# A change to a kernel

A Trainium2 kernel in raw Bass. Each change is traced through the code before it is run; then its result is given, and at the end why.

## The inputs

From the reference program:

~~~python
D_MODEL = 1024
BATCH = 1
SEQ = 512
DEPTH = 2
MEM_LEN = 256
ROPE_THETA = 10000.0
EPS = 1e-6
Q_BLOCK = 128
MAX_POS_OFFSET = 4096
DIFF_HEADS = 8
DIFF_HEAD_DIM = 64
DIFF_V_DIM = 2 * DIFF_HEAD_DIM
DIFF_QK_W = DIFF_HEADS * 2 * DIFF_HEAD_DIM
DIFF_V_W = DIFF_HEADS * DIFF_V_DIM
MLA_HEADS = 8
MLA_Q_LORA = 384
MLA_KV_LORA = 256
MLA_NOPE_DIM = 64
MLA_ROPE_DIM = 32
MLA_V_DIM = 64
MLA_QK_DIM = MLA_NOPE_DIM + MLA_ROPE_DIM
MLA_V_W = MLA_HEADS * MLA_V_DIM
CROSS_HEADS = 4
CROSS_HEAD_DIM = 128
CROSS_W = CROSS_HEADS * CROSS_HEAD_DIM
N_BRANCHES = 3
D_FF = 4 * D_MODEL
IN_SIZES = (DIFF_QK_W, DIFF_QK_W, DIFF_V_W, MLA_Q_LORA, MLA_KV_LORA + MLA_ROPE_DIM, CROSS_W, N_BRANCHES * D_MODEL)
IN_WIDTH = sum(IN_SIZES)
D_MIX = D_MODEL
W_GROUP = D_MIX // 4
HEAD_DIM = 64
ROT_DIM = HEAD_DIM // 4
ROPE_THETA_2 = 500000.0
DSA_HEADS = W_GROUP // HEAD_DIM
IDX_HEADS = 8
IDX_DIM = 32
IDX_ROT = IDX_DIM // 4
DSA_TOPK = 256
NSA_HEADS = W_GROUP // HEAD_DIM
CMP_LEN = 32
def setup_inputs(seed=0):
    out = dict(first_inputs(seed))
    for name, value in second_inputs(seed + 1).items():
        if name != "x":
            out[name + "_2"] = value
    return out
def setup_inputs(seed=0):
    import zlib
    import numpy as np
    out = dict(_drawn_inputs(seed))
    spreads = {}
    factors = {'g_mix': 4.753,
     'b_gate': 8.0,
     'diff_q_gain': 8.0,
     'diff_k_gain': 7.863,
     'diff_lambda': 3.702,
     'diff_out_gain': 7.744,
     'mla_qa_gain': 8.0,
     'mla_kva_gain': 8.0,
     'mla_q_gain': 8.0,
     'mla_k_gain': 8.0,
     'mem_gain': 8.0,
     'cross_q_gain': 8.0,
     'cross_k_gain': 8.0,
     'g_mlp': 2.876,
     'pe_cmp_2': 64.0,
     'norm_w_2': 4.89,
     'w_cmp_k_2': 8.0,
     'w_cmp_v_2': 3.893,
     'pool_scale_2': 8.0}
    for name, (base, spread) in spreads.items():
        noise = np.random.default_rng([zlib.crc32(name.encode()), seed]).standard_normal(out[name].shape)
        drawn = base * np.exp(spread * noise) if base else spread * noise
        out[name] = __import__('jax').numpy.asarray(drawn.astype(out[name].dtype))
    for name, factor in factors.items():
        out[name] = (out[name] * factor).astype(out[name].dtype)
    return out
~~~

## The kernel

This version passes the check below. Parts that the changes do not touch are left out, as marked.

~~~python
from contextlib import ExitStack
import math
import numpy as np
import concourse.bass as bass
from concourse import mybir
F32 = mybir.dt.float32
BF16 = mybir.dt.bfloat16
F32R = mybir.dt.float32r
I32 = mybir.dt.int32
ALU = mybir.AluOpType
ACT = mybir.ActivationFunctionType
AX = mybir.AxisListType
P = 128
SEQ, D, DEPTH, MEM = 512, 1024, 2, 256
TT = SEQ // P
KC = D // P
W512 = 512
EPS = 1e-6
NEG = -1e30
MARK = -3e38
DH, DHD = 8, 64
MH, MQK, MNOPE, MROPE, MV = 8, 96, 64, 32, 64
QLORA, KVLORA = 384, 256
CH, CHD = 4, 128
FF = 4 * D
C_DQ, C_DV, C_LAT, C_XQ, C_GATE = 0, 2048, 3072, 3744, 4256
LATW = QLORA + KVLORA + MROPE
HD2, IH, ID, TOPK = 64, 8, 32, 128
NCMP, CLEN, CSTR = 31, 32, 16
ROT, IROT = 16, 8
A_Q, A_K, A_V, A_QI, A_KI, A_WI = 0, 256, 320, 384, 640, 672
A_W = 680
Z_AGATE, Z_B, Z_BGATE, Z_C = 680, 936, 1588, 1844
B_Q, B_KC, B_VC, B_KS, B_VS, B_KW, B_VW, B_G = 0, 256, 320, 384, 448, 512, 576, 640
B_W = 652
SLOTS = 4
PARTS = 2
def per_slab(g):
    return 2 if g["cols"][1] == W512 // 2 and g["chunks"] % 2 == 0 else 1
def slabs_of(groups):
    return [(name, k) for name, g in groups.items() if g.get("w") is not None for k in range(0, g["chunks"], per_slab(g))]
class Order:
    def __init__(self, groups):
        self.groups = groups
        self.names = list(groups)
        hosts = [n for n in self.names if "inside" not in groups[n]]
        self.half = {n: k % 2 for k, n in enumerate(hosts)}
        self.half |= {n: 1 - self.half[groups[n]["inside"]] for n in self.names if n not in self.half}
    def index(self, name):
        return self.names.index(name)
    def emptied(self, name):
        upto = self.names[:self.index(name) + 1]
        return (sum(self.groups[n]["by"] == "act" for n in upto),
                sum(self.groups[n]["by"] == "dve" for n in upto))
def program(nc, io, out):
    ctx = ExitStack()
    with ctx:
        def sb(name, shape, dt=F32):
            return ctx.enter_context(nc.sbuf_tensor(name, shape, dt))
        def sem(name):
            return ctx.enter_context(nc.semaphore(name))
# ... lines 62 to 69 left out
            "parts": sb("weight_parts", [P, PARTS, 2, W512], F32R),
# ... lines 71 to 86 left out
        for name, where, at, chunks, width in (("memt", "arena_at", 0, KC, MEM), ("ot", "arena_at", 0, 16, SEQ),
                                               ("ut", "arena_at", 0, 16, SEQ), ("latt", "outs_at", 0, 5, SEQ),
                                               ("mrg", "outs_at", 0, KC, SEQ)):
# ... lines 90 to 92 left out
        m["ps"] = ctx.enter_context(nc.psum_tensor("ps", [P, 8, W512], F32))
# ... lines 94 to 109 left out
def prologue(nc, io, m, loaded, x_landed, angles, sines):
# ... lines 111 to 121 left out
    MAGIC = 1.5 * 2 ** 23
    PI = float(np.nextafter(np.float32(math.pi), np.float32(0)))
    with nc.Block() as block:
        @block.sync
        def _(sp):
            sp.dma_start(m["ident"][:], io["c_ident"]).then_inc(loaded, 16)
            sp.dma_start(masks, io["c_masks"]).then_inc(loaded, 16)
            sp.dma_start(freq, io["c_freq"].partition_broadcast(P)).then_inc(loaded, 16)
            with nc.allow_non_contiguous_dma("positions, four bytes each"):
                sp.dma_start(pos_i, io["positions"].rearrange("a (t p) -> p (a t)", p=P)).then_inc(loaded, 16)
            for t in range(2, TT):
                sp.dma_start(m["x"][:, t, :], io["x"][0, t * P:(t + 1) * P, :]).then_inc(x_landed, 16)
        @block.vector
        def _(dve):
# ... lines 136 to 147 left out
            for k, shift in ((0, 0.25), (1, 0.0)):
# ... lines 149 to 154 left out
                v.drain()
                for i, c in enumerate((C1, C2, C3)):
                    v.scalar_tensor_tensor(r, turns, -c, ang if i == 0 else r, ALU.mult, ALU.add)
                    v.drain()
# ... lines 159 to 165 left out
        def _(act):
            for t in range(2):
                act.dma_start(m["x"][:, t, :], io["x"][0, t * P:(t + 1) * P, :]).then_inc(x_landed, 16)
            act.wait_ge(x_landed, 16 * TT)
            for t in range(TT):
                nc.scalar.activation(view(m["arena"], t * D, D), m["x"][:, t, :], ACT.Square, accum_out=m["x_squares"][:, 0, t:t + 1])
            act.wait_ge(angles, 1)
            nc.scalar.activation(rope[:], red, ACT.Sin)
            nc.scalar.drain().then_inc(sines, 1)
LAYER_SEMS = (
    "slab_high", "slab_split",
    "parts_free",
    "high_written",
    "banks_full",
    "act_emptied", "dve_emptied",
    "squares", "squares_used",
    "mean_squares", "roots",
    "small_loaded", "mem_loaded", "lam_dots", "lam_exps",
    "mem_normed", "h_normed", "cross_normed", "latent_normed", "diff_roped", "mla_roped",
    "outs_ready", "gated", "merging_done", "merged_high", "merged",
    "scores", "maxed", "exped", "scaled", "turned", "turned_copied", "weighted", "finished",
    "index_scores", "index_relu", "index_added",
    "a_ready", "b_ready", "blocks_ready", "cmp_done", "cmp_ready", "chosen", "feature_done", "pooled",
    "w_small", "left_turned", "left_split", "h_normed_act", "row_scaled", "row_squares", "x_added", "pool_mixed", "mla_scales",
)
class Layer:
    def __init__(self, nc, m, s, groups, layer):
        self.nc, self.m, self.s, self.groups, self.layer = nc, m, s, groups, layer
        self.order = Order(groups)
        self.slabs = slabs_of(groups)
        self.slab_at = {key: n for n, key in enumerate(self.slabs)}
        self.last = [None, None]
        self.highs = 0
        self.high_by_act = ()
        self.first_wait = {}
    def banks(self, name):
        k = self.order.half[name]
        return self.m["ps"][:, 4 * k:4 * k + 4, :]
    def load_slabs(self, sp):
        for n, (name, k) in enumerate(self.slabs):
            g = self.groups[name]
            if n >= SLOTS:
                sp.wait_ge(self.s["slab_split"], n - SLOTS + 1)
            c0, width = g["cols"]
            r0, per = g.get("row0", 0) + k * P, per_slab(g)
            src = g["w"][bass.ds(self.layer, 1), r0:r0 + per * P, c0:c0 + width]
            sp.dma_start(self.m["ring"][:, n % SLOTS, 0:per * width].rearrange("p (k n) -> p k n", k=per),
                         src.rearrange("a (k p) n -> p (a k) n", p=P)).then_inc(self.s["slab_landed"][n % SLOTS], 16)
    def parts_of(self, n):
        g = self.groups[self.slabs[n][0]]
        width = g["cols"][1] * per_slab(g)
        return (self.m["ring"][:, n % SLOTS, 0:width],) + tuple(self.m["parts"][:, n % PARTS, j, 0:width] for j in range(2))
    def wait_slab(self, eng, n):
        eng.wait_ge(self.s["slab_landed"][n % SLOTS], 16 * (n // SLOTS + 1))
        if n >= PARTS:
            old, k_old = self.slabs[n - PARTS]
            last_of = lambda x: self.groups[x]["chunks"] - per_slab(self.groups[x])
            if k_old == last_of(old):
                eng.wait_ge(self.s["banks_full"], self.order.index(old) + 1)
            else:
                eng.wait_ge(self.s["parts_free"], sum(c < last_of(x) for x, c in self.slabs[:n - PARTS + 1]))
    def split_slabs(self, pool, between=None):
        for n, (name, k) in enumerate(self.slabs):
            if between and k == 0 and name in between:
                between[name]()
            raw, high, low = self.parts_of(n)
            if n not in self.high_by_act:
                self.wait_slab(pool, n)
                self.nc.gpsimd.tensor_tensor(high, raw, self.m["zero"][:].broadcast_to([P, raw.shape[1]]),
                                             ALU.add).then_inc(self.s["slab_high"], 1)
            pool.wait_ge(self.s["slab_high"], n + 1)
            self.nc.gpsimd.tensor_tensor(low, raw, high.bitcast(F32), ALU.subtract).then_inc(self.s["slab_split"], 1)
    def write_slab_highs(self, act, numbers):
        for n in numbers:
            raw, high, _ = self.parts_of(n)
            self.wait_slab(act, n)
            act.wait_ge(self.s["slab_high"], n)
            self.nc.scalar.activation(high, raw, ACT.Copy).then_inc(self.s["slab_high"], 1)
    def emptied(self, eng, name):
        a, d = self.order.emptied(name)
        if a:
            eng.wait_ge(self.s["act_emptied"], a)
        if d:
            eng.wait_ge(self.s["dve_emptied"], d)
    def begin(self, pe, name):
        half = self.order.half[name]
        if self.last[half]:
            self.emptied(pe, self.last[half])
        self.last[half] = name
        if half in self.first_wait:
            pe.wait_ge(*self.first_wait.pop(half))
    def attend(self, pe, A, lo, hi, before_turns=None, projection=None, finished=None):
# ... lines 258 to 260 left out
            def scores():
                self.emptied(pe, first)
                A.scores(lo)
                A.scores(lo + 1)
            self.project(pe, *before_turns, {4: scores})
        else:
            self.emptied(pe, first)
        parts = [(0, A.scores), (3, A.turn), (4, A.weight)]
        for i in range(lo, hi + 1):
            A.round(i, lo, hi, parts, ahead)
            if i == lo:
                self.emptied(pe, max(self.last, key=self.order.index))
        self.first_wait = {0: (self.s["exped"], hi), 1: (self.s["finished"], finished or hi)}
        tail = [lambda i=i: A.round(i, lo, hi, parts) for i in (hi + 1, hi + 2, hi + 3)]
        if projection:
            self.project(pe, *projection, {1 + k: f for k, f in enumerate(tail)})
        else:
            for f in tail:
                f()
    def project(self, pe, name, act, before=None):
        self.begin(pe, name)
        g, banks, parts = self.groups[name], self.banks(name), self.m["parts"]
        width, chunks, at = g["cols"][1], g["chunks"], g.get("at", 0)
        per = per_slab(g)
        for k in range(0, chunks, per):
            n = self.slab_at[name, k]
            if before and k in before:
                before[k]()
            tiles = g.get("tiles", TT) if g["major"] == "token" else width // P
            for i, (a, b) in enumerate(((0, 0), (1, 0), (0, 1))):
                if i != 1:
                    pe.wait_ge(self.s["slab_split" if b else "slab_high"], n + 1)
                for j in range(per):
                    w, h = parts[:, n % PARTS, b, j * width:(j + 1) * width], act[a][:, at + k + j, :]
                    ends = dict(start=k + j == 0 and i == 0, stop=k + j == chunks - 1 and i == 2)
                    for t in range(tiles):
                        cut = slice(t * P, (t + 1) * P)
                        if g["major"] == "token":
                            last = self.nc.tensor.matmul(banks[:, t, 0:width], h[:, cut], w, **ends)
                        else:
                            last = self.nc.tensor.matmul(banks[:, t, :], w[:, cut], h, **ends)
            last.then_inc(self.s["banks_full" if k + per == chunks else "parts_free"], 1)
    def turn(self, pe, name, tiles, per_bank=W512):
        self.begin(pe, name)
        banks = self.banks(name)
        for bank, col, src in tiles:
            width = src.shape[1]
            dst = banks[0:width, bank, col:col + P]
            if width == P:
                last = self.nc.tensor.transpose(dst, src, self.m["ident"][:])
            else:
                last = self.nc.tensor.matmul(dst, src, self.m["ident"][:], start=True, stop=True)
        last.then_inc(self.s["banks_full"], 1)
    def turn_rows(self, pe, names, rows, normed):
        for name in names:
            self.begin(pe, name)
        for t, (signal, count) in enumerate(normed):
            pe.wait_ge(self.s[signal], count)
            for k, name in enumerate(names):
                for c in range(4):
                    src = rows[:, t, (4 * k + c) * P:(4 * k + c + 1) * P]
                    last = pe.transpose(self.banks(name)[:, c, t * P:(t + 1) * P], src, self.m["ident"][:])
                if t == TT - 1:
                    last.then_inc(self.s["banks_full"], 1)
    def add_scaled(self, dve, name, half, scale):
        v, x = self.nc.vector, self.m["x"]
        self.full(dve, name)
        for t in range(TT):
            cols = x[:, t, half * W512:(half + 1) * W512]
            last = v.scalar_tensor_tensor(cols, self.banks(name)[:, t, :], scale[:, t:t + 1], cols, ALU.mult, ALU.add)
        last.then_inc(self.s["dve_emptied"], 1)
    def add_left(self, dve, name, junk, scale=None):
        v, x, sq = self.nc.vector, self.m["x"], self.m["x_squares"]
        if scale is not None:
            self.add_scaled(dve, name, 0, scale)
        else:
            self.full(dve, name)
            v.tensor_tensor(x[:, :, 0:W512], self.banks(name), x[:, :, 0:W512], ALU.add).then_inc(self.s["dve_emptied"], 1)
        v.drain()
        for t in range(TT):
            cols = x[:, t, 0:W512]
            v.scalar_tensor_tensor(junk[:, t, 0:W512], cols, 1.0, cols, ALU.mult, ALU.mult, accum_out=sq[:, 0, t:t + 1])
    def add_right(self, dve, name, times, scale=None):
        v, x = self.nc.vector, self.m["x"]
        self.full(dve, name)
        for t in range(TT):
            cols = x[:, t, W512:]
            if scale is None:
                v.tensor_tensor(cols, self.banks(name)[:, t, :], cols, ALU.add).then_inc(self.s["x_added"], 1)
            else:
                v.scalar_tensor_tensor(cols, self.banks(name)[:, t, :], scale[:, t:t + 1], cols,
                                       ALU.mult, ALU.add).then_inc(self.s["x_added"], 1)
        v.drain().then_inc(self.s["dve_emptied"], 1)
        dve.wait_ge(self.s["row_squares"], times)
    def square_right(self, act, times, junk):
        x, sq = self.m["x"], self.m["x_squares"]
        for t in range(TT):
            act.wait_ge(self.s["x_added"], TT * (times - 1) + t + 1)
            last = self.nc.scalar.activation(junk[:, t, W512:], x[:, t, W512:], ACT.Square, accum_out=sq[:, 1, t:t + 1])
        last.then_inc(self.s["row_squares"], 1)
    def row_scales(self, dve, stat):
        v, sq = self.nc.vector, self.m["x_squares"]
        v.tensor_tensor(stat, sq[:, 0, :], sq[:, 1, :], ALU.add)
        v.drain()
        v.tensor_scalar(stat, stat, 1.0 / D, EPS, ALU.mult, ALU.add).then_inc(self.s["mean_squares"], 1)
    def norm_even(self, dve, stat, roots, rows, dst):
        v = self.nc.vector
        dve.wait_ge(self.s["roots"], roots)
        v.reciprocal(stat, stat).then_inc(self.s["row_scaled"], 1)
        v.drain()
        for t in range(0, TT, 2):
            v.tensor_scalar(dst[:, t, :], rows[:, t, :], stat[:, t:t + 1], None, ALU.mult).then_inc(self.s["h_normed"], 1)
    def norm_odd(self, act, stat, times, rows, dst):
        act.wait_ge(self.s["row_scaled"], times)
        for t in range(1, TT, 2):
            self.nc.scalar.activation(dst[:, t, :], rows[:, t, :], ACT.Copy, scale=stat[:, t:t + 1]).then_inc(self.s["h_normed_act"], 1)
    def full(self, eng, name):
        eng.wait_ge(self.s["banks_full"], self.order.index(name) + 1)
    def write_high(self, name, pieces):
        self.full(self.nc.scalar, name)
        for high, low, src, gain in pieces:
            self.nc.scalar.activation(high, src, ACT.Copy, scale=gain).then_inc(self.s["high_written"], 1)
    def write_low(self, name, pieces, per_bank=1):
        for i, (high, low, src, gain) in enumerate(pieces):
            if i % per_bank == 0:
                self.highs += per_bank
                self.nc.vector.wait_ge(self.s["high_written"], self.highs)
            last = self.nc.vector.scalar_tensor_tensor(low, src, gain, high.bitcast(F32), ALU.mult, ALU.subtract)
        last.then_inc(self.s["dve_emptied"], 1)
class Attention:
    def __init__(self, nc, m, s, units):
        self.nc, self.m, self.s, self.units = nc, m, s, units
    def round(self, i, lo, hi, parts, ahead=0):
        for lag, step in parts:
            if lo + (0 if lag else ahead) <= i - lag < hi:
                step(i - lag)
    def steps(self, lo, hi, *parts, between=None, ahead=0):
        for i in range(lo, hi + max(lag for lag, _ in parts)):
            self.round(i, lo, hi, parts, ahead)
            if between and i in between:
                between[i]()
# ... lines 402 to 416 left out
    def turn(self, u):
        pe, a = self.nc.tensor, self.units[u]
        if "joined" in a:
            pe.wait_ge(self.s["scaled"], a["scaled"])
            pe.wait_ge(self.s["turned_copied"], u - 1)
            for kb in range(0, a["n"], P):
                last = pe.transpose(self.m["ps"][:, 4 + u % 2, kb:kb + P], self.m["probs"][:, u % 3, 0, kb:kb + P], self.m["ident"][:])
            last.then_inc(self.s["turned"], 1)
            return
        if "scaled" in a:
            pe.wait_ge(self.s["scaled"], a["scaled"])
        else:
            pe.wait_ge(self.s["exped"], u + 1)
        if u >= 1:
            pe.wait_ge(self.s["turned_copied"], u)
        for j in range(2):
            for kb in range(0, a["n"], P):
                src = self.m["probs"][:, u % 3, j, kb:min(kb + P, a["n"])]
                width = src.shape[1]
                dst = self.m["ps"][0:width, 4 + j, kb:kb + P]
                if width == P:
                    last = pe.transpose(dst, src, self.m["ident"][:])
                else:
                    last = pe.matmul(dst, src, self.m["ident"][:], start=True, stop=True)
        last.then_inc(self.s["turned"], 1)
# ... lines 442 to 463 left out
    def weight_by_columns(self, u, blocks, rows):
        pe, a = self.nc.tensor, self.units[u]
        if a["room"]:
            pe.wait_ge(self.s["finished"], a["room"])
        for kb in range(blocks):
            for j in range(2):
                last = pe.matmul(self.m["ps"][64 * j:64 * (j + 1), a["bank"], a["i"] * P:(a["i"] + 1) * P],
                                 a["v"][j](kb), self.m["probs_t"][0:rows, u % 2, j, kb * P:(kb + 1) * P],
                                 start=a["first"] and kb == 0, stop=a["last"] and kb == blocks - 1)
        last.then_inc(self.s["weighted"], 1)
# ... lines 474 to 501 left out
    def maximum(self, u):
        dve, a = self.nc.vector, self.units[u]
        dve.wait_ge(self.s["scores"], u + 1)
        out = self.m["negmax"][:, u % 4, :]
        last = dve.tensor_reduce(out, self.m["ps"][:, 2 * (u % 2):2 * (u % 2) + 2, 0:a["n"]],
                                 AX.X, ALU.max, negate=True)
        if a.get("may_be_empty"):
            dve.drain()
            last = dve.tensor_scalar(out, out, 1e20, None, ALU.min)
        last.then_inc(self.s["maxed"], 1)
    def exp(self, u):
        act, a = self.nc.scalar, self.units[u]
        act.wait_ge(self.s["maxed"], u + 1)
        if u >= 3:
            act.wait_ge(self.s["turned"], u - 2)
        for j in range(2):
            last = act.activation(self.m["probs"][:, u % 3, j, 0:a["n"]],
                                  self.m["ps"][:, 2 * (u % 2) + j, 0:a["n"]], ACT.Exp,
                                  bias=self.m["negmax"][:, u % 4, j:j + 1],
                                  accum_out=self.m["rowsum"][:, u % 8, j:j + 1])
        last.then_inc(self.s["exped"], 1)
    def copy(self, u):
        act, a = self.nc.scalar, self.units[u]
        act.wait_ge(self.s["turned"], u + 1)
        if u >= 2:
            act.wait_ge(self.s["weighted"], u - 1)
        rows, width = min(P, a["n"]), max(P, a["n"])
        if "joined" in a:
            act.activation(self.m["probs_t"][:, u % 2, 0, 0:width], self.m["ps"][:, 4 + u % 2, 0:width],
                           ACT.Copy).then_inc(self.s["turned_copied"], 1)
            return
        act.activation(self.m["probs_t"][0:rows, u % 2, :, 0:width], self.m["ps"][0:rows, 4:6, 0:width],
                       ACT.Copy).then_inc(self.s["turned_copied"], 1)
def view(buf, at, *shape):
    size = int(np.prod(shape))
    names = "abcd"[:len(shape)]
    flat = buf[:, at:at + size]
    if len(shape) == 1:
        return flat
    return flat.rearrange(f"p ({' '.join(names)}) -> p {' '.join(names)}",
                          **{n: x for n, x in zip(names[1:], shape[1:])})
class Columns:
    def __init__(self, buf):
        self.buf, self.at = buf, 0
    def take(self, *shape):
        got = view(self.buf, self.at, *shape)
        self.at += int(np.prod(shape))
        assert self.at <= self.buf.shape[1], self.at
        return got
def bc(ap, shape, *axes):
    for a in axes:
        ap = ap.unsqueeze(a)
    return ap.broadcast_to(list(shape))
def block_one(nc, io, m, s, layer):
    tok = lambda w, c0, width, chunks=KC, by="act", **kw: dict(w=w, cols=(c0, width), chunks=chunks, major="token", by=by, **kw)
    feat = lambda w, c0, chunks=KC, by="act", **kw: dict(w=w, cols=(c0, W512), chunks=chunks, major="feature", by=by, **kw)
    turned, parts = dict(by="act"), dict(by="dve")
    w_in = io["w_in"]
    groups = {
        "h_t0": parts, "h_t1": parts, "mem_t": parts,
        "xq": tok(w_in, C_XQ, W512),
        "mk": tok(io["w_mem_kv"], 0, W512, tiles=2), "mv": tok(io["w_mem_kv"], W512, W512, tiles=2),
        "dq0": tok(w_in, 0, W512, by="dve"), "xq_t": dict(turned, inside="dq1"), "mk_t": dict(turned, inside="dq1"),
        "dq1": tok(w_in, W512, W512, by="dve"), "dk0": tok(w_in, 2 * W512, W512, by="dve"), "dk1": tok(w_in, 3 * W512, W512),
        "lat0": tok(w_in, C_LAT, LATW // 2),
        "d_t0": dict(turned, inside="lat1"), "d_t1": dict(turned, inside="lat1"), "d_t2": dict(turned, inside="lat1"),
        "d_t3": dict(turned, inside="lat1"), "lat1": tok(w_in, C_LAT + LATW // 2, LATW // 2),
        "lat_t0": dict(parts, inside="dv0"), "lat_t1": dict(parts, inside="dv0"), "dv0": tok(w_in, C_DV, W512),
        "qb0": tok(io["w_mla_qb"], 0, W512, QLORA // P), "qb1": tok(io["w_mla_qb"], W512, MH * MQK - W512, QLORA // P),
        "kvb0": tok(io["w_mla_kvb"], 0, W512, KVLORA // P, at=3), "kvb1": tok(io["w_mla_kvb"], W512, W512, KVLORA // P, at=3),
        "dv1": tok(w_in, C_DV + W512, W512),
        "m_t0": turned, "m_t1": turned, "m_t2": turned, "m_t3": turned,
    }
    merge_order = ["gate00", "o_t0", "o_t1", "o_t3", "gate01", "y00", "y01", "gate02", "y02"]
    hosts = {"o_t0": "gate01", "o_t1": "gate01", "o_t3": "gate01"}
    merge_order += [f"{kind}1{b}" for b in range(3) for kind in ("gate", "y")]
    y_of = ((io["w_diff_o"], KC, 0), (io["w_mla_o"], 4, 8), (io["w_cross_o"], 4, 12))
    for name in merge_order:
        half, b = int(name[-2]) if name[0] != "o" else 0, int(name[-1])
        if name[0] == "g":
            groups[name] = feat(w_in, C_GATE + b * D + half * W512)
        elif name[0] == "y":
            groups[name] = feat(y_of[b][0], half * W512, y_of[b][1], by="dve", at=y_of[b][2])
        else:
            groups[name] = dict(parts, inside=hosts[name])
    for half in range(2):
        groups[f"wo{half}"] = tok(io["w_out"], half * W512, W512, by="dve")
    groups["h2_t1"] = dict(parts, inside="up00")
    ups = FF // W512 // 2
    for f in range(2):
        for j in range(ups):
            groups[f"up{f}{j}"] = feat(io["w_mlp1"], (f * ups + j) * W512, by="dve")
        for half in range(2):
            groups[f"down{f}{half}"] = tok(io["w_mlp2"], half * W512, W512, FF // P // 2, by="dve", row0=f * FF // 2)
    L = Layer(nc, m, s, groups, layer)
    full = L.full
    mk0, mv0 = L.slab_at["mk", 0], L.slab_at["mv", 0]
    highs_mk, highs_mv = range(mk0 + 3, mv0 + 1), range(mv0 + 4, mv0 + KC)
    led = ("dq1", "dk0", "dk1")
    L.high_by_act = set(highs_mk) | set(highs_mv) | {L.slab_at[name, 0] + k for name in led for k in range(KC)}
    x, ht, arena, outs, ps, ident = m["x"], m["ht"], m["arena"], m["outs"], m["ps"], m["ident"]
    qk = view(arena, 0, TT, 2048)
    qkt = view(arena, 8192, 16, SEQ)
    dv = view(arena, 16384, TT, D)
    memx = view(arena, 8192, 2, D)
    memt, latt, ot, mrg, ut = m["memt"], m["latt"], m["ot"], m["mrg"], m["ut"]
    xq = view(arena, 12288, TT, W512)
    mk = view(arena, 14336, 2, W512)
    hn = view(arena, 16384, TT, D)
    xqt = view(arena, 16384, CH, SEQ)
    mkt = view(arena, 18432, CH, MEM)
    mv = view(arena, 19456, 2, W512)
    qm = view(arena, 0, TT, MH, MQK)
    km = view(arena, 3072, TT, MH, MQK)
    vm = view(arena, 6144, TT, MH, MV)
# ... lines 617 to 646 left out
    FINISHED = U2 + MH // 2
# ... lines 648 to 666 left out
    A = Attention(nc, m, s, units)
# ... lines 668 to 687 left out
    n_small = 16 * len(small)
    def four(name, dst, at, gains, width=SEQ):
        return [(dst[0][:, at + c, :], dst[1][:, at + c, :], L.banks(name)[:, c, 0:width], gains(at + c)) for c in range(4)]
    col = lambda buf: (lambda k: buf[:, k:k + 1])
# ... lines 692 to 699 left out
    with nc.Block() as block:
        @block.sync
        def _(sp):
            sp.dma_start(memx, io["mem"].rearrange("a (t p) d -> p (a t) d", p=P)).then_inc(s["mem_loaded"], 16)
            L.load_slabs(sp)
        @block.gpsimd
        def _(pool):
            def scale_mla():
                pool.wait_ge(s["mla_scales"], 1)
                for src, st in ((qm, st_qm), (km, st_km)):
                    for t in range(TT):
                        nc.gpsimd.tensor_tensor(src[:, t], src[:, t], bc(st[:, t, :], [P, MH, MQK], 2),
                                                ALU.mult).then_inc(s["mla_roped"], 1)
            L.split_slabs(pool, {"gate00": scale_mla})
        @block.tensor
        def _(pe):
            def when_emptied(first, second):
                return {0: lambda: L.emptied(pe, first), 4: lambda: L.emptied(pe, second)}
# ... lines 718 to 725 left out
            def turn_xq():
                pe.wait_ge(s["cross_normed"], 1)
                L.turn(pe, "xq_t", [(h, t * P, xq[:, t, h * P:(h + 1) * P]) for h in range(CH) for t in range(TT)])
            def turn_mk():
                L.turn(pe, "mk_t", [(h, t * P, mk[:, t, h * P:(h + 1) * P]) for h in range(CH) for t in range(2)])
            def turn_latent(k):
                L.emptied(pe, "lat1")
                chunks = range(4) if k == 0 else (4,)
                lat_chunk = lambda t, c: latq[:, t, c * P:(c + 1) * P] if c < 3 else latkv[:, t, (c - 3) * P:(c - 2) * P]
                L.turn(pe, f"lat_t{k}", [(c % 4, t * P, lat_chunk(t, c)) for c in chunks for t in range(TT)])
            def turn_diff(k):
                pe.wait_ge(s["diff_roped"], 1)
                L.turn(pe, f"d_t{k}", [(c, t * P, qk[:, t, (4 * k + c) * P:(4 * k + c + 1) * P]) for c in range(4) for t in range(TT)])
# ... lines 739 to 754 left out
            def turn_out(k):
                if k == 0:
                    pe.wait_ge(s["outs_ready"], 1)
                src, off = ((od, 0), (od, 4 * P), None, (oc, 0))[k]
                L.turn(pe, f"o_t{k}", [(c, t * P, src[:, t, off + c * P:off + (c + 1) * P]) for c in range(4) for t in range(TT)])
# ... lines 760 to 762 left out
            for name in merge_order[1:]:
                if name[0] == "g":
                    L.project(pe, name, ht, woven.get(name))
                elif name[0] == "y":
                    L.project(pe, name, ot, woven.get(name) or {0: made[name[-1]]})
            L.project(pe, "wo0", mrg, {4 * k: lambda k=k: pe.wait_ge(s["merged"], k + 1) for k in range(2)})
            def turn_x(banks, at):
                for t in range(TT):
                    for c in range(4):
                        last = pe.transpose(banks[:, c, t * P:(t + 1) * P], x[:, t, at + c * P:at + (c + 1) * P], ident[:])
                return last
            def turn_left():
                L.emptied(pe, "wo0")
                turn_x(L.banks("wo0"), 0).then_inc(s["left_turned"], 1)
            def turn_right():
                L.begin(pe, "h2_t1")
                turn_x(L.banks("h2_t1"), W512).then_inc(s["banks_full"], 1)
            L.project(pe, "wo1", mrg, {3: turn_left})
            for f in range(2):
                for j in range(ups):
                    if f == j == 0:
                        L.project(pe, "up00", ht, {0: lambda: pe.wait_ge(s["left_split"], 1), 2: turn_right,
                                                   4: lambda: L.emptied(pe, "h2_t1")})
                    else:
# ... lines 787 to 791 left out
        def _(act):
            a = nc.scalar
            emptied, root = s["act_emptied"], [0]
            def load_small(which):
                with nc.allow_non_contiguous_dma("vectors of a layer, four bytes each"):
                    for dst, src in which:
                        act.dma_start(dst, src).then_inc(s["small_loaded"], 16)
            load_small(small[:2])
            def roots(buf):
                root[0] += 1
                act.wait_ge(s["mean_squares"], root[0])
                a.activation(buf, buf, ACT.Sqrt).then_inc(s["roots"], 1)
            squares = [0]
            def square(name, tiles=TT):
                if squares[0]:
                    act.wait_ge(s["squares_used"], squares[0])
                squares[0] += 1
                a.activation(sq[:, 0:tiles * W512].rearrange("p (t n) -> p t n", t=tiles), L.banks(name)[:, 0:tiles, :],
                             ACT.Square).then_inc(s["squares"], 1)
            def empty(name, dst, tiles=4, width=W512):
                full(act, name)
                a.activation(dst, L.banks(name)[:, 0:tiles, 0:width], ACT.Copy).then_inc(emptied, 1)
            def scaled(name, pieces):
                full(act, name)
                for dst, bank, rows, width, gain in pieces:
                    last = a.activation(dst, L.banks(name)[0:rows, bank, 0:width], ACT.Copy, scale=gain)
                last.then_inc(emptied, 1)
# ... lines 819 to 888 left out
            def round_out(u):
                act.wait_ge(s["weighted"], u + 1)
                h, i = units[u]["pair"], units[u]["i"]
                a.activation(od[:, i, h * P:(h + 1) * P], ps[:, 6 + u % 2, 0:P], ACT.Copy,
                             scale=m["recip"][:, u % 8, 0:1]).then_inc(s["finished"], 1)
# ... lines 894 to 898 left out
            def round_high(u):
                if units[u]["closing"]:
                    act.wait_ge(s["weighted"], u + 1)
                    a.activation(ot[0][:, 8 + units[u]["pair"], :], ps[:, units[u]["bank"], :], ACT.Copy).then_inc(s["high_written"], 1)
            A.steps(U2, U3, (3, A.copy), (0, A.exp), (4, round_high))
            roots(st_o)
            for name in merge_order:
# ... lines 906 to 917 left out
                elif name[-1] == "2":
                    half = int(name[-2])
                    act.wait_ge(s["merging_done"], half + 1)
                    a.activation(mrg[0][:, 4 * half:4 * half + 4, :], merging, ACT.Copy).then_inc(s["merged_high"], 1)
            act.wait_ge(s["left_turned"], 1)
            for high, low, src, gain in left:
                a.activation(high, src, ACT.Copy, scale=gain).then_inc(s["high_written"], 1)
# ... lines 925 to 940 left out
        def _(dve):
            v = nc.vector
            norm, used = [0], [0]
            def rstd(buf, sizes):
                v.drain()
                for part, size in sizes:
                    last = v.tensor_scalar(part, part, 1.0 / size, EPS, ALU.mult, ALU.add)
                last.then_inc(s["mean_squares"], 1)
                norm[0] += 1
                dve.wait_ge(s["roots"], norm[0])
                v.reciprocal(buf, buf)
                v.drain()
            def sum_squares(dst, src, junk):
                v.scalar_tensor_tensor(junk, src, 1.0, src, ALU.mult, ALU.mult, accum_out=dst)
            def head_sums(dst, tiles, heads, width):
                used[0] += 1
                dve.wait_ge(s["squares"], used[0])
                v.tensor_reduce(dst, sq[:, 0:tiles * heads * width].rearrange("p (t h d) -> p t h d", t=tiles, h=heads),
                                AX.X, ALU.add).then_inc(s["squares_used"], 1)
# ... lines 960 to 1024 left out
                def sums():
                    v.tensor_tensor(y1, y1, turns[0], ALU.subtract)
                    v.tensor_tensor(y2, y2, turns[1], ALU.add)
                    v.drain()
                    v.tensor_tensor(dst, dst, bc(stat, [P, TT, 8, DHD], 3), ALU.mult)
                    v.drain()
# ... lines 1031 to 1093 left out
            def square_mla(t, which):
                (src, st), squared = both[which], squared_of[which]
                v.tensor_tensor(squared, src[:, t:t + 2], src[:, t:t + 2], ALU.mult)
                v.drain()
                v.tensor_reduce(st[:, t:t + 2, :], squared, AX.X, ALU.add)
                v.drain()
            def mean_mla():
                v.tensor_scalar(st_both, st_both, 1.0 / MQK, EPS, ALU.mult, ALU.add).then_inc(s["mean_squares"], 1)
                norm[0] += 1
            def rstd_mla():
                dve.wait_ge(s["roots"], norm[0])
                v.reciprocal(st_both, st_both)
                v.drain()
                v.tensor_scalar(st_qm, st_qm, MQK ** -0.5, None, ALU.mult)
                v.drain().then_inc(s["mla_scales"], 1)
            pieces = [lambda t=t: square_mla(t, 1) for t in range(0, TT, 2)]
            pieces += [mean_mla, rstd_mla]
# ... lines 1111 to 1117 left out
            def round_low(u):
                if units[u]["closing"]:
                    chunk = 8 + units[u]["pair"]
                    L.highs += 1
                    dve.wait_ge(s["high_written"], L.highs)
                    v.tensor_tensor(ot[1][:, chunk, :], ps[:, units[u]["bank"], :], ot[0][:, chunk, :].bitcast(F32),
                                    ALU.subtract).then_inc(s["finished"], 1)
# ... lines 1125 to 1158 left out
            for high, low, src, gain in left:
                L.highs += 1
                dve.wait_ge(s["high_written"], L.highs)
                last = v.scalar_tensor_tensor(low, src, gain, high.bitcast(F32), ALU.mult, ALU.subtract)
            last.then_inc(s["left_split"], 1)
            L.add_right(dve, "wo1", 1)
            sqs = m["x_squares"]
# ... lines 1166 to 1171 left out
            for f in range(2):
# ... lines 1173 to 1176 left out
                                    ALU.subtract).then_inc(s["dve_emptied"], 1)
                if f == 0:
                    for half in range(2):
                        L.add_scaled(dve, f"down{f}{half}", half, st_h)
            v.drain()
            L.add_left(dve, "down10", hn, st_h)
            L.add_right(dve, "down11", 2, st_h)
def block_two(nc, io, m, s, layer):
    w_in, x, ht, arena, outs, ps, ident = io["w_in_2"], m["x"], m["ht"], m["arena"], m["outs"], m["ps"], m["ident"]
    tok = lambda w, c0, width, by="act": dict(w=w, cols=(c0, width), chunks=KC, major="token", by=by)
    feat = lambda c0, width=W512: dict(w=w_in, cols=(c0, width), chunks=KC, major="feature", by="act")
    turned, by_dve = dict(by="act"), dict(by="dve")
    wo = lambda half: tok(io["w_out_2"], half * W512, W512, "dve")
    groups = {
        "h_t0": by_dve, "h_t1": by_dve,
        "za0": tok(w_in, 0, A_W // 2), "za1": tok(w_in, A_W // 2, A_W // 2),
        "zb0": tok(w_in, Z_B, B_W // 2), "zb1": tok(w_in, Z_B + B_W // 2, B_W // 2),
        "a_t0": turned, "a_t1": turned, "ix10": turned, "ix11": turned,
        "ag": feat(Z_AGATE, 256), "b_t0": turned, "b_t1": turned, "ix20": turned, "ix21": turned,
        "bg": feat(Z_BGATE, 256), "cmp": turned, "f0": feat(Z_C), "ix30": turned, "ix31": turned,
        "f1": feat(Z_C + W512), "f2": feat(Z_C + 2 * W512), "cmp_t": turned,
        "pool": by_dve, "wo0": wo(0), "wo1": wo(1),
    }
    L = Layer(nc, m, s, groups, layer)
    full = L.full
    ar = Columns(arena)
    za, zb = ar.take(TT, A_W), ar.take(TT, B_W)
    qat, kat, qit, kit, qbt = ar.take(2, SEQ), ar.take(SEQ), ar.take(2, SEQ), ar.take(SEQ), ar.take(2, SEQ)
    kst, kwt = ar.take(SEQ), ar.take(SEQ)
    kcv_at = ar.at
    kcv = ar.take(SEQ)
    blocks = ar.take(CLEN, NCMP)
    kcmp, vcmp, kcmpt = ar.take(2, HD2), ar.take(2 * HD2), ar.take(NCMP)
    relu_at = ar.at
    relu = ar.take(2, 4, SEQ)
    pads = [view(arena, at, 2, 16 + SEQ) for at in (relu_at + 2048, relu_at + 2048 + 1056, kcv_at)]
    fresh = [view(arena, relu_at + SEQ * k, SEQ) for k in range(2)]
    score, work = ar.take(SEQ), ar.take(SEQ)
    chosen = ar.take(TT * 256).bitcast(BF16).rearrange("p (t n) -> p t n", t=TT)
    dup = ar.take(4, TT, P)
    fm = view(outs, 0, 16, SEQ)
    hn = view(outs, 0, TT, D)
    junk = view(arena, 0, TT, D)
# ... lines 1220 to 1251 left out
    A = Attention(nc, m, s, units)
    U = len(units)
# ... lines 1254 to 1268 left out
    with nc.Block() as block:
        @block.sync
        def _(sp):
            L.load_slabs(sp)
        @block.gpsimd
        def _(pool):
            nc.gpsimd.memset(pool_w, 0.0).then_inc(s["w_small"], 1)
            L.split_slabs(pool)
        @block.tensor
        def _(pe):
# ... lines 1279 to 1283 left out
            def index_scores(i, quad):
                name = f"ix{i}{quad}"
                L.begin(pe, name)
                for r in range(4):
                    last = t_.matmul(L.banks(name)[:, r, 0:(i + 1) * P], qit[32 * r:32 * r + 32, quad, i * P:(i + 1) * P],
                                     kit[32 * r:32 * r + 32, 0:(i + 1) * P], start=True, stop=True)
                last.then_inc(s["banks_full"], 1)
            pe.wait_ge(s["a_ready"], 1)
            L.turn(pe, "a_t0", [(b, t * P, src) for t in range(TT) for b, src in enumerate(
# ... lines 1293 to 1308 left out
            for j in range(CLEN):
                for b, r in enumerate(rows):
                    last = t_.matmul(L.banks("cmp")[0:NCMP, b, 0:HD2], blocks[r, j, :], wcmp[r, j, :],
                                     start=j == 0, stop=j == CLEN - 1)
            last.then_inc(s["banks_full"], 1)
            L.project(pe, "f0", ht)
            index_scores(3, 0)
# ... lines 1316 to 1320 left out
            t_.matmul(L.banks("cmp_t")[:, 0, 0:NCMP], kcmp[0:NCMP].rearrange("p a e -> p (a e)"), ident[0:NCMP, 0:NCMP],
                      start=True, stop=True).then_inc(s["banks_full"], 1)
            L.attend(pe, A, 0, U, finished=4)
            pe.wait_ge(s["pooled"], 1)
            L.begin(pe, "pool")
            for k in range(2):
                last = t_.matmul(L.banks("pool")[:, k, :], pool_w[:, k, :], fm[:, 12 + k, :], start=True, stop=True)
            last.then_inc(s["banks_full"], 1)
            L.project(pe, "wo0", mixed, {0: lambda: pe.wait_ge(s["finished"], 4), 6: lambda: pe.wait_ge(s["pool_mixed"], 1)})
            L.project(pe, "wo1", mixed)
        @block.scalar
        def _(act):
            a = nc.scalar
            done = s["act_emptied"]
            def load_small(which):
                with nc.allow_non_contiguous_dma("vectors of a layer, four bytes each"):
                    for dst, src in which:
                        act.dma_start(dst, src).then_inc(s["small_loaded"], 16)
            load_small(small[:1])
            def empty(name, pieces):
                full(act, name)
                for dst, src, func, scale in pieces:
                    last = a.activation(dst, src, func, scale=scale)
                last.then_inc(done, 1)
            def relu_of(w):
                i, quad = index[w]
                name = f"ix{i}{quad}"
                full(act, name)
                if w >= 2:
                    act.wait_ge(s["index_added"], w - 1)
                a.activation(relu[:, w % 2, :, 0:(i + 1) * P], L.banks(name)[:, :, 0:(i + 1) * P], ACT.Relu,
                             scale=ID ** -0.5).then_inc(done, 1)
# ... lines 1353 to 1356 left out
            for k in range(2):
                L.write_high(f"h_t{k}", split[k])
            act.wait_ge(s["w_small"], 1)
            load_small(small[1:])
            for name, dst, at, width in (("za0", za, 0, A_W // 2), ("za1", za, A_W // 2, A_W // 2), ("zb0", zb, 0, B_W // 2), ("zb1", zb, B_W // 2, B_W // 2)):
# ... lines 1362 to 1386 left out
        def _(dve):
            v = nc.vector
            def rotate(x1, x2, cos, sin, shape):
                a_, b_ = (view(tmp, 1024 * k, *shape)[0:x1.shape[0]] for k in range(2))
                v.tensor_tensor(a_, x2, sin, ALU.mult)
                v.tensor_tensor(b_, x1, sin, ALU.mult)
                v.drain()
                v.tensor_tensor(x1, x1, cos, ALU.mult)
                v.tensor_tensor(x2, x2, cos, ALU.mult)
                v.drain()
                v.tensor_tensor(x1, x1, a_, ALU.subtract)
                v.tensor_tensor(x2, x2, b_, ALU.add)
                v.drain()
            def rotate_heads(buf, at, heads, width, half, table):
                hv = buf[:, :, at:at + heads * width].rearrange("p t (h d) -> p t h d", h=heads)
                shape = (TT, heads, half)
                cs = [bc(rope2[:, :, table + k * half:table + (k + 1) * half], (P,) + shape, 2) for k in range(2)]
                rotate(hv[:, :, :, 0:half], hv[:, :, :, half:2 * half], cs[0], cs[1], shape)
# ... lines 1405 to 1491 left out
            def piece(k):
                v.drain()
                ops[k]()
                if k == n_pool - 1:
                    v.drain().then_inc(s["pooled"], 1)
            assert len(ops) <= U - 2
            v.drain()
            def close(n):
                unit = units[n]
                if unit["closing"]:
                    dve.wait_ge(s["weighted"], n + 1)
                    chunk, new = unit["chunk"], fresh[unit["pair"]]
                    v.tensor_tensor(new, ps[:, unit["bank"], :], fm[:, chunk, :], ALU.mult)
                    v.drain()
                    v.tensor_copy(mixed[0][:, chunk, :], new)
                    v.drain()
                    v.tensor_tensor(mixed[1][:, chunk, :], new, mixed[0][:, chunk, :].bitcast(F32),
                                    ALU.subtract).then_inc(s["finished"], 1)
            A.steps(0, U, (0, A.maximum), (1, A.scale), (4, close), between={2 + k: lambda k=k: piece(k) for k in range(len(ops))})
            def mix_in(src, at, chunks):
                v.drain()
                v.tensor_copy(mixed[0][:, at:at + chunks, :], src)
                v.drain()
                return v.tensor_tensor(mixed[1][:, at:at + chunks, :], src, mixed[0][:, at:at + chunks, :].bitcast(F32), ALU.subtract)
# ... lines 1516 to 1519 left out
            last.then_inc(s["dve_emptied"], 1)
            mix_in(fm[:, 14:16, :], 6, 2).then_inc(s["pool_mixed"], 1)
            L.add_left(dve, "wo0", junk)
            L.add_right(dve, "wo1", 1)
# ... lines 1524 to 1528 left out
        def _(sp):
            sp.dma_start(gain, io["final_norm_w_2"].partition_broadcast(P)).then_inc(loaded, 16)
            for t in range(TT):
                sp.wait_ge(tables, t + 1)
                sp.dma_start(out[0, t * P:(t + 1) * P, :], y[:, t, :]).then_inc(stored, 16)
            sp.wait_ge(stored, 16 * TT)
        @block.scalar
        def _(act):
            act.wait_ge(angles, 2)
            nc.scalar.activation(st, st, ACT.Sqrt).then_inc(sines, 1)
        @block.vector
        def _(dve):
            v = nc.vector
            v.tensor_tensor(st, m["x_squares"][:, 0, :], m["x_squares"][:, 1, :], ALU.add)
            v.drain()
            v.tensor_scalar(st, st, 1.0 / D, EPS, ALU.mult, ALU.add).then_inc(angles, 1)
            dve.wait_ge(sines, 2)
            v.reciprocal(st, st)
            v.drain()
            dve.wait_ge(loaded, 5 * 16)
            for t in range(TT):
                v.scalar_tensor_tensor(y[:, t, :], x[:, t, :], st[:, t:t + 1], gain, ALU.mult, ALU.mult).then_inc(tables, 1)
# ... lines 1551 to 1560 left out
    def rope2(pos, half):
        inv = (500000.0 ** (-np.arange(half, dtype=f) / f(half)).astype(np.float64)).astype(f)
        ang = pos.astype(f)[:, None] * inv[None, :]
        return np.concatenate([np.cos(ang), np.sin(ang)], axis=1).astype(f)
# ... lines 1565 to 1574 left out
_INS = ["x", "mem", "positions", "g_mix", "w_in", "b_gate", "diff_q_gain", "diff_k_gain", "diff_lambda",
# ... lines 1576 to 1579 left out
def kernel(**inputs):
# ... lines 1581 to 1583 left out
    arrays, io = {}, {}
    given = {name: np.ascontiguousarray(inputs[name]) for name in _INS}
    for name, a in {**given, **constants()}.items():
        arrays[f"in_{name}"] = a
        io[name] = nc.dram_tensor(f"in_{name}", a.shape, mybir.dt.from_np(a.dtype), kind="ExternalInput").ap()
    out = nc.dram_tensor("out", (1, SEQ, D), F32, kind="ExternalOutput").ap()
# ... lines 1590 to 1593 left out
~~~

## The check

Each version is built for the chip and then run in the instruction-level simulator with its race detector on. The run must end, and the outputs must be finite and agree with the reference within bounds. A version can fail by a data race, a semaphore race, a deadlock, NaN or inf, wrong values, a read of memory that it has not written, or a refusal by the build. The simulator fills memory that was never written with NaN and refuses most reads of bytes that still belong to an earlier tile.

## Change 1, to the kernel above

~~~diff
--- before.py
+++ after.py
@@ -186,7 +186,7 @@
     "scores", "maxed", "exped", "scaled", "turned", "turned_copied", "weighted", "finished",
     "index_scores", "index_relu", "index_added",
     "a_ready", "b_ready", "blocks_ready", "cmp_done", "cmp_ready", "chosen", "feature_done", "pooled",
-    "w_small", "left_turned", "left_split", "h_normed_act", "row_scaled", "row_squares", "x_added", "pool_mixed", "mla_scales",
+    "w_small", "left_turned", "left_split", "h_normed_act", "row_scaled", "row_squares", "x_added", "tile_full", "pool_mixed", "mla_scales",
 )
 class Layer:
     def __init__(self, nc, m, s, groups, layer):
@@ -287,6 +287,9 @@
             if before and k in before:
                 before[k]()
             tiles = g.get("tiles", TT) if g["major"] == "token" else width // P
+            if "by_tile" in g and k + per == chunks:
+                last = self.last_slab_by_tile(pe, g, n, k, banks, act)
+                break
             for i, (a, b) in enumerate(((0, 0), (1, 0), (0, 1))):
                 if i != 1:
                     pe.wait_ge(self.s["slab_split" if b else "slab_high"], n + 1)
@@ -300,6 +303,15 @@
                         else:
                             last = self.nc.tensor.matmul(banks[:, t, :], w[:, cut], h, **ends)
             last.then_inc(self.s["banks_full" if k + per == chunks else "parts_free"], 1)
+    def last_slab_by_tile(self, pe, g, n, k, banks, act):
+        pe.wait_ge(self.s["slab_split"], n + 1)
+        for t in range(TT):
+            for i, (a, b) in enumerate(((0, 0), (1, 0), (0, 1))):
+                w, h = self.m["parts"][:, n % PARTS, b, 0:W512], act[a][:, k, t * P:(t + 1) * P]
+                last = self.nc.tensor.matmul(banks[:, t, 0:W512], h, w, start=False, stop=i == 2)
+            if t < TT - 1:
+                last.then_inc(self.s["tile_full"], 1)
+        return last
     def turn(self, pe, name, tiles, per_bank=W512):
         self.begin(pe, name)
         banks = self.banks(name)
@@ -342,9 +354,12 @@
             v.scalar_tensor_tensor(junk[:, t, 0:W512], cols, 1.0, cols, ALU.mult, ALU.mult, accum_out=sq[:, 0, t:t + 1])
     def add_right(self, dve, name, times, scale=None):
         v, x = self.nc.vector, self.m["x"]
-        self.full(dve, name)
         for t in range(TT):
             cols = x[:, t, W512:]
+            if t < TT - 1:
+                dve.wait_ge(self.s["tile_full"], (TT - 1) * (times - 1) + t + 1)
+            else:
+                self.full(dve, name)
             if scale is None:
                 v.tensor_tensor(cols, self.banks(name)[:, t, :], cols, ALU.add).then_inc(self.s["x_added"], 1)
             else:
@@ -585,14 +600,15 @@
         else:
             groups[name] = dict(parts, inside=hosts[name])
     for half in range(2):
-        groups[f"wo{half}"] = tok(io["w_out"], half * W512, W512, by="dve")
+        groups[f"wo{half}"] = tok(io["w_out"], half * W512, W512, by="dve", **(dict(by_tile=True) if half else {}))
     groups["h2_t1"] = dict(parts, inside="up00")
     ups = FF // W512 // 2
     for f in range(2):
         for j in range(ups):
             groups[f"up{f}{j}"] = feat(io["w_mlp1"], (f * ups + j) * W512, by="dve")
         for half in range(2):
-            groups[f"down{f}{half}"] = tok(io["w_mlp2"], half * W512, W512, FF // P // 2, by="dve", row0=f * FF // 2)
+            groups[f"down{f}{half}"] = tok(io["w_mlp2"], half * W512, W512, FF // P // 2, by="dve", row0=f * FF // 2,
+                                         **(dict(by_tile=True) if f and half else {}))
     L = Layer(nc, m, s, groups, layer)
     full = L.full
     mk0, mv0 = L.slab_at["mk", 0], L.slab_at["mv", 0]
@@ -1195,7 +1211,7 @@
         "ag": feat(Z_AGATE, 256), "b_t0": turned, "b_t1": turned, "ix20": turned, "ix21": turned,
         "bg": feat(Z_BGATE, 256), "cmp": turned, "f0": feat(Z_C), "ix30": turned, "ix31": turned,
         "f1": feat(Z_C + W512), "f2": feat(Z_C + 2 * W512), "cmp_t": turned,
-        "pool": by_dve, "wo0": wo(0), "wo1": wo(1),
+        "pool": by_dve, "wo0": wo(0), "wo1": dict(wo(1), by_tile=True),
     }
     L = Layer(nc, m, s, groups, layer)
     full = L.full
~~~

### Trace

1. The hunks, in order.
 - `LAYER_SEMS`: one new name, `tile_full`.
 - `project`: for a group with `by_tile`, the last slab goes through `last_slab_by_tile`, followed by `break`. It touches the group's four PSUM banks and the `parts` slot.
 - New method `last_slab_by_tile`: waits `slab_split`, runs three matmuls per tile, and increments `tile_full` for tiles 0 to 2.
 - `add_right`: the single `full` wait becomes `tile_full` waits for t = 0..2 and `full` for t = 3.
 - `block_one` groups: `wo1` and `down11` get `by_tile`.
 - `block_two` groups: `wo1` gets `by_tile`.

2. Which groups take the new path? `dict(by_tile=True) if half else {}` marks `wo1` only. `if f and half` marks `down11` only. These are the names given to `add_right`: `"wo1", 1` and `"down11", 2` in block one, `"wo1", 1` in block two. Consumers and producers pair up.

3. The operands of the last slab. `wo1` has `cols=(512, 512)` and `chunks=8`. Its width is not 256, so `per_slab` gives 1 and the last k is 7. `down11` has 16 chunks, so its last k is 15. The old index was `at + k + j` with `at` 0 and j 0, so `act[a][:, k, ...]` names the same chunk. The width is 512 in both. `start=False` matches the old expression, since k is not 0. Each bank therefore receives the same 24 products for `wo1`, with `start` only at k = 0, i = 0. No operand problem here.

4. The wait for the weight parts. The old code waited `slab_high >= n+1` for the high part and `slab_split >= n+1` for the low. The new code waits only `slab_split >= n+1`. In `split_slabs`, `pool.wait_ge(self.s["slab_high"], n + 1)` stands before the subtraction that increments `slab_split`. So the n+1st split implies the high part, and nothing is read early.

5. PSUM use while tiles complete. After tile 0's third matmul, `tile_full` is 1 and VectorE may read `banks[:, 0, :]`. TensorE then writes `banks[:, 1, :]`. Each `banks[:, t, :]` is 512 fp32, 2 KiB, so each tile is one bank. The Trainium skill says TensorE matmuls complete in program order, and that accesses collide only within one bank and quadrant. Tile 0's bank receives no later write from this group, so the early read is clean.

6. `tile_full` values. With `times` 1 the waits are 0 + t + 1 = 1, 2, 3. With `times` 2 they are 3 + t + 1 = 4, 5, 6. The producer adds 3 per call, so the totals are 3 and then 6. The only incrementing queue is TensorE. How semaphores are created or cleared between layers is in omitted lines of `program`, but `x_added` is counted the same way, with `TT * (times - 1)`. Values agree.

7. The end of the group. Is `banks_full` still incremented for `wo1`? The helper increments only under `if t < TT - 1`; at t = 3 it returns `last` without an increment. The caller is:
 `last = self.last_slab_by_tile(pe, g, n, k, banks, act)`
 `break`
 The `if` sits in the body of `for k in range(0, chunks, per):`, outside the `for i` loop. The `break` therefore leaves the k loop. The line
 `last.then_inc(self.s["banks_full" if k + per == chunks else "parts_free"], 1)`
 is also in the body of the k loop, at the same level as the `if` and after the `for i` loop. It is skipped. `project` has no statement after the loop. So tile 3's last matmul signals nothing, and `banks_full` is never raised for `wo1`.

8. Counting `banks_full` in block one. Names in dictionary order: 3 for `h_t0`, `h_t1`, `mem_t`; `xq` is 4th, `mk` 5, `mv` 6, `dq0` 7, `xq_t` 8, `mk_t` 9, `dq1` 10, `dk0` 11, `dk1` 12, `lat0` 13, `d_t0..3` 17, `lat1` 18, `lat_t0..1` 20, `dv0` 21, `qb0` 22, `qb1` 23, `kvb0` 24, `kvb1` 25, `dv1` 26, `m_t0..3` 30. `merge_order` adds 15, giving 45; `wo0` is 46 and `wo1` is 47. So `full(dve, "wo1")` waits for 47. With one increment per earlier group, the value after `wo1` is 46.

9. Could a later group supply the 47th? TensorE goes on to `project(pe, "up00", ...)`. Slabs k = 0 to 6 of `up00` raise `parts_free` only. Its hook `2: turn_right` would raise `banks_full` for `h2_t1`. Two things block that.
 - At up00's k = 1, slab n - 2 is wo1's k = 7, which is `last_of`. So `wait_slab` does `eng.wait_ge(self.s["banks_full"], self.order.index(old) + 1)`, that is 47. GpSimd never writes that high part, and TensorE stops at `slab_high` for k = 1 (hook 2 comes at k = 2).
 - Even past that, `turn_right` calls `L.begin(pe, "h2_t1")`. `h2_t1` is hosted by `up00`, so its half is the one opposite `up00`, the half of `wo1`. `begin` waits for `wo1` to be emptied, which is the `v.drain().then_inc(self.s["dve_emptied"], 1)` behind the stuck VectorE wait.

 `turn_left` raises `left_turned`, not `banks_full`. No other TensorE work is reachable, so 47 is not met.

10. The other engines at that point. VectorE has added tiles 0, 1 and 2 (`tile_full` = 3, `x_added` = 3) and waits for `banks_full` 47 at t = 3. ScalarE waits in `square_right` for `x_added` 4 once it gets there. SyncE waits on `slab_split` once the ring is full. Nothing remains that can move.

11. The remaining places. `down11` and block two's `wo1` lose their `banks_full` in the same way, but are not reached. One extra semaphore name against the 256 on the core, of which some are reserved, cannot be totalled from the printed lines, and nothing suggests it matters.

12. Weighing. The early bank reads and the `tile_full` counts hold. The skipped `banks_full` increment is certain on every schedule, since it follows from Python control flow. It is met in block one at `wo1`, before any output is written. The forecast is a deadlock, with VectorE, GpSimd and TensorE each waiting, directly or in turn, for the 47th `banks_full`.

Verdict before the run: it deadlocks (chance of passing: 2 in 100).

### Result

The version deadlocked.

~~~text
DeadlockException: Deadlock detected!
simulate(): machine quiescent with 39 timeline(s) still parked — deadlock:
  core 0 I-10006: parked on SemWait { wait: SyncWait { sync_type: semaphore, id: 157, ant_name: Some("x_added"), wait_mode: sem_ge_imm, wait_value: Some(4), wait_reg: None }, receive_overhead_ns: 8 }
  core 0 I-10849: parked on SemWait { wait: SyncWait { sync_type: semaphore, id: 110, ant_name: Some("banks_full"), wait_mode: sem_ge_imm, wait_value: Some(47), wait_reg: None }, receive_overhead_ns: 7 }
  core 0 I-15118: parked on SemWait { wait: SyncWait { sync_type: semaphore, id: 107, ant_name: Some("slab_split"), wait_mode: sem_ge_imm, wait_value: Some(196), wait_reg: None }, receive_overhead_ns: 0 }
  core 0 I-2746: parked on SemWait { wait: SyncWait { sync_type: semaphore, id: 110, ant_name: Some("banks_full"), wait_mode: sem_ge_imm, wait_value: Some(47), wait_reg: None }, receive_overhead_ns: 35 }
[cut]
~~~

## Trying a fix

Step 7 found it. The waits for `banks_full` 47 are step 8's count for `wo1`; `x_added` 4 and `slab_split` 196 follow from it, and the rest is cut. The helper call must raise `banks_full` before `break`, which also covers `down11` and block two's `wo1`.

~~~diff
--- before.py
+++ after.py
@@ -289,5 +289,5 @@
             tiles = g.get("tiles", TT) if g["major"] == "token" else width // P
             if "by_tile" in g and k + per == chunks:
-                last = self.last_slab_by_tile(pe, g, n, k, banks, act)
+                self.last_slab_by_tile(pe, g, n, k, banks, act).then_inc(self.s["banks_full"], 1)
                 break
             for i, (a, b) in enumerate(((0, 0), (1, 0), (0, 1))):
~~~

The matmul returned for tile 3 now raises `banks_full` to 47, and it has no other increment, so VectorE and the reuse of the `parts` slot proceed. Each bank is complete before its wait passes. The remaining risk is that `square_right` now writes its junk while TensorE still reads the last slab's operands, whose placement is partly left out, and that `tile_full` is cleared between layers like `x_added`. Both are likely sound. Chance of passing: 90 in 100.

The patched version passed the check.

The run confirms that `banks_full` on tile 3's matmul cures the fault, in all three `by_tile` groups; the patched version was not run on a chip. No order beyond the count that `project` owed is added, and the `tile_full` overlap is kept. The forecast's views on `square_right`'s junk and on clearing `tile_full` were guesses at left-out lines. The helper's `act[a][:, k, ...]` still ignores `at`, harmless while no `by_tile` group sets it.

## Why change 1 failed

The rule comes from the code: every path through `project` owes one `banks_full` increment per group, because `full` and `wait_slab` count groups by their index. Before the change no `break` stood in the loop, so each group's last slab reached the shared `then_inc`. A chip would hang too: the Trainium skill's page "Debugging Trainium Hangs" names unsatisfiable semaphore waits as a cause.

The trace in hindsight. The forecast was right, and for the real cause. Step 7 decided it, and step 8's count recounts correctly. Steps 9 and 10 named the other printed waits. Step 6 left the handling of semaphores between layers open, because those lines are left out; the failing run stopped before it mattered, and the patched version passed through both blocks with those counts. Step 11 saw the same loss in `down11` and in block two's `wo1`, which the failing run did not reach; in the patched version the same line serves them.

To carry over. When a special case leaves a loop early with `break`, list every statement it now skips in that loop body, above all the semaphore increment, and check that the new path raises each one once.
